# A change to a kernel

A Trainium2 kernel in raw Bass. Each change is traced through the code before it is run; then its result is given, and at the end why.

## The inputs

From the reference program:

~~~python
D_MODEL = 1024
BATCH = 1
SEQ = 512
DEPTH = 2
MIX_WIDTH = D_MODEL
MLA_HEADS = 8
MLA_NOPE_DIM = 64
MLA_ROPE_DIM = 32
MLA_V_DIM = 64
MLA_Q_LORA = 384
MLA_KV_LORA = 256
MLA_WIDTH = MLA_HEADS * MLA_V_DIM
ROPE_THETA = 10000.0
Q_BLOCK = 128
CONV_CH = MIX_WIDTH - MLA_WIDTH
CONV_GROUPS = 8
CONV_K = 31
IN_COLS = MLA_Q_LORA + MLA_KV_LORA + MLA_ROPE_DIM + 2 * CONV_CH
D_FF = 2816
FFN_CONV_K = 3
EPS = 1e-6
N_MIXERS = 2
N_SSD_LAYERS = (DEPTH + 1) // 2
N_HGRN_LAYERS = DEPTH // 2
SSD_EXPAND = 2
SSD_D_INNER = SSD_EXPAND * D_MODEL
SSD_HEAD_DIM = 64
SSD_N_HEADS = SSD_D_INNER // SSD_HEAD_DIM
SSD_N_GROUPS = 4
SSD_HEADS_PER_GROUP = SSD_N_HEADS // SSD_N_GROUPS
SSD_D_STATE = 128
SSD_CONV_WIDTH = 4
SSD_CHUNK = 128
SSD_BC_DIM = SSD_N_GROUPS * SSD_D_STATE
SSD_CONV_DIM = SSD_D_INNER + 2 * SSD_BC_DIM
SSD_IN_DIM = SSD_D_INNER + SSD_CONV_DIM + SSD_N_HEADS
HGRN_EXPAND = 128
HGRN_N_HEADS = D_MODEL // HGRN_EXPAND
HGRN_HEAD_V = D_MODEL // HGRN_N_HEADS
def setup_inputs(seed=0):
    out = dict(first_inputs(seed))
    for name, value in second_inputs(seed + 1).items():
        if name != "x":
            out[name + "_2"] = value
    return out
def setup_inputs(seed=0):
    import zlib
    import numpy as np
    out = dict(_drawn_inputs(seed))
    spreads = {}
    factors = {'g_mix': 8.0,
     'g_q': 8.0,
     'g_kv': 8.0,
     'b_dw_conv': 4.575,
     'g_conv_ln': 8.0,
     'b_conv_ln': 8.0,
     'g_ffn': 4.776,
     'b_dw_ffn': 4.981,
     'g_final': 2.945,
     'ssd_conv_b_2': 6.57,
     'ssd_d_2': 8.0,
     'ssd_norm_w_2': 8.0,
     'hgrn_norm_w_2': 8.0}
    for name, (base, spread) in spreads.items():
        noise = np.random.default_rng([zlib.crc32(name.encode()), seed]).standard_normal(out[name].shape)
        drawn = base * np.exp(spread * noise) if base else spread * noise
        out[name] = __import__('jax').numpy.asarray(drawn.astype(out[name].dtype))
    for name, factor in factors.items():
        out[name] = (out[name] * factor).astype(out[name].dtype)
    return out
~~~

## The kernel

This version passes the check below. Parts that the changes do not touch are left out, as marked.

~~~python
import math
from contextlib import ExitStack
import numpy as np
import concourse.bass as bass
from concourse import mybir
F32 = mybir.dt.float32
F32R = mybir.dt.float32r
I32 = mybir.dt.int32
U8 = mybir.dt.uint8
ALU = mybir.AluOpType
ACT = mybir.ActivationFunctionType
AX = mybir.AxisListType.X
P = 128
S = 512
TT = S // P
D = 1024
KD = D // P
DEPTH = 2
HEADS, NOPE, ROPE, VDIM = 8, 64, 32, 64
QK = NOPE + ROPE
Q_LORA, KV_LORA = 384, 256
KQ, KKV = Q_LORA // P, KV_LORA // P
CONV_CH, CONV_K = 512, 31
CT = CONV_CH // P
# ... lines 25 to 30 left out
BLK = 8 * P
R = 4
# ... lines 33 to 64 left out
C_NW = C_DS + DI // P
C_LG = C_NW + DI // P
C_LB = C_LG + 4 * KD
C_LOW = C_LB + 4 * KD
C_HN = C_LOW + HH
NPRM = C_HN + 1
# ... lines 71 to 82 stand in the diff
LBLK = W_IN + W_KV + W_UQ + W_O + W_UP + W_DN
O_KV = W_IN
O_UQ = O_KV + W_KV
O_WO = O_UQ + W_UQ
O_UP = O_WO + W_O
O_DN = O_UP + W_UP
assert LBLK % R == 0 and O_UP % R == 0 and O_WO % R == 0
NB1 = DEPTH * LBLK
assert NB1 % R == 0
# ... lines 92 to 119 left out
TILES = [(0, "dt")] + [(0, c) for c in CONV_T]
# ... lines 121 to 134 left out
def program(nc, xT, wts, prm_d, pos_d, ident_d, tri_d, lev_d, pT, out):
    es = ExitStack()
    with es:
        def sem(name):
            return es.enter_context(nc.semaphore(name))
        top = [16512]
        def at(name, shape, dt=F32, off=None):
            size = int(np.prod(shape[1:])) * mybir.dt.size(dt)
            if off is None:
                off = top[0]
                top[0] += (size + 31) // 32 * 32
            return nc.alloc_sbuf_tensor_at(name, shape, dt, offset=off), off
        w_raw, _ = at("w_raw", [P, R, BLK])
        w_hi, _ = at("w_hi", [P, R, BLK], F32R)
        w_lo, _ = at("w_lo", [P, R, BLK], F32R)
        xres, _ = at("xres", [P, KD, S])
        x_hi, o_xhi = at("x_hi", [P, KD, S], F32R)
        x_lo, o_xlo = at("x_lo", [P, KD, S], F32R)
        ident, _ = at("ident", [P, P])
        ones, _ = at("ones", [P, P])
        rope_cs, o_rope = at("rope_cs", [P, S])
        rstd, _ = at("rstd", [P, S])
# ... lines 157 to 175 stand in the diff
        p_t, _ = at("p_t", [P, 2, TT, S], F32, o_xlo)
# ... lines 177 to 182 stand in the diff
        kvf, _ = at("kvf", [P, KKV, S], F32, o_uhi)
        cqf, _ = at("cqf", [P, KQ, S], F32, o_uhi + 2 * 2048)
        cq_hi, _ = at("cq_hi", [P, KQ, S], F32R)
        cq_lo, _ = at("cq_lo", [P, KQ, S], F32R)
        kv_hi, _ = at("kv_hi", [P, KKV, S], F32R)
        kv_lo, _ = at("kv_lo", [P, KKV, S], F32R)
        mrow, _ = at("mrow", [P, 2, S], F32R, o_uhi)
        ptmp, _ = at("ptmp", [P, 2, S], F32, o_uhi + 10240)
        q_hi, o_qhi = at("q_hi", [P, 2, S], F32R)
        q_lo, _ = at("q_lo", [P, 2, S], F32R)
        a_sb, _ = at("a_sb", [P, S], F32, o_qhi)
        g_sb, _ = at("g_sb", [P, S], F32, o_qhi + 2048)
        sg_sb, _ = at("sg_sb", [P, S], F32, o_qhi + 4096)
        qf, _ = at("qf", [P, S])
        wtmp, _ = at("wtmp", [P, S], F32, o_yc + 3 * 2048)
        krlo, _ = at("krlo", [P, S], F32R, o_qhi + 6144)
        mixer_end = top[0]
        top[0] = big
        f_hi, _ = at("f_hi", [P, FT, S], F32R)
        f_lo, _ = at("f_lo", [P, FT, S], F32R)
        xn, _ = at("xn", [P, 2, S])
        yz0, _ = at("yz0", [P, 2, S], F32, o_sq)
        yz1, _ = at("yz1", [P, 1, S])
        yz2, _ = at("yz2", [P, 1, S], F32, o_ssum)
        yz = [(yz0[:, 0, :], yz0[:, 1, :]), (yz1[:, 0, :], yz2[:, 0, :])]
        sgz, _ = at("sgz", [P, S], F32, o_root)
        ffn_end = top[0]
        top[0] = big
        y, o_y = at("y", [P, DI // P, S])
        xs, o_work = at("xs", [P, 2, GT, S])
        xdt, _ = at("xdt", [P, TT, GT * P])
        wx, _ = at("wx", [P, TT - 1, GT * P])
        hst, _ = at("hst", [P, TT - 1, GT * P])
        bT, _ = at("bT", [P, S])
        cT, _ = at("cT", [P, 2, S])
        b_l, _ = at("b_l", [P, TT - 1, P])
        cb, _ = at("cb", [P, S])
        seg, _ = at("seg", [P, 2, S])
        ctu, _ = at("ctu", [P, 2, S - P])
        cs, _ = at("cs", [P, S])
        cs_hi, _ = at("cs_hi", [P, S], F32R)
        cs_lo, _ = at("cs_lo", [P, S], F32R)
        csT, _ = at("csT", [P, TT, SH])
        dtT, _ = at("dtT", [P, TT, SH])
        w_t, _ = at("w_t", [P, TT, SH])
        dec, _ = at("dec", [P, TT, SH])
        cend, _ = at("cend", [P, TT, SH], F32, o_y + 4 * 2048)
        ident_r, _ = at("ident_r", [P, SH], F32R)
        aex, _ = at("aex", [P, 1])
        tri, _ = at("tri", [P, P], F32, o_onr)
        ssd_end = top[0]
        dtw = [at(f"dtw{i}", [P, S], F32, o_y + (8 + i) * 2048)[0] for i in range(8)]
        y2_hi, _ = at("y2_hi", [P, 8, S], F32R, o_work)
        y2_lo, _ = at("y2_lo", [P, 8, S], F32R, o_work + 16384)
        top[0] = big
        a_hi, _ = at("a_hi", [P, HF, S], F32R)
        a_lo, _ = at("a_lo", [P, HF, S], F32R)
        rl, _ = at("rl", [P, 2, S])
        sqf, _ = at("sqf", [P, 2, S])
        pf, _ = at("pf", [P, KP, S])
        p_hi, _ = at("p_hi", [P, KP, S], F32R)
        p_lo, _ = at("p_lo", [P, KP, S], F32R)
        sgp, _ = at("sgp", [P, 2, S])
        mlp_end = top[0]
        top[0] = big
        xg_hi, _ = at("xg_hi", [P, KD, S], F32R)
        xg_lo, _ = at("xg_lo", [P, KD, S], F32R)
        o_hi, o_lo = x_hi, x_lo
        qT, _ = at("qT", [P, S])
        sk, _ = at("sk", [P, S])
        kw, _ = at("kw", [P, 2, S])
        qw, _ = at("qw", [P, 2, S])
        fch, _ = at("fch", [P, 2, 2 * S])
        vT, _ = at("vT", [P, S])
        vt, _ = at("vt", [P, TT, P])
        sgh, _ = at("sgh", [P, 2, S])
        dg, _ = at("dg", [P, TT, P])
        offd, _ = at("offd", [P, 2, 384])
        osq, _ = at("osq", [P, S])
        ov, _ = at("ov", [P, S])
        rn, _ = at("rn", [P, S])
        lev, _ = at("lev", [P, DIAG, P], I32)
# ... lines 265 to 267 left out
        ps = [es.enter_context(nc.psum_tensor(f"ps{i}", [P, S], F32)) for i in range(8)]
# ... lines 269 to 277 left out
        x_split = sem("x_split")
        x_sq = sem("x_sq")
        sq_used = sem("sq_used")
        sum_ready = sem("sum_ready")
        stat_ready = sem("stat_ready")
# ... lines 283 to 294 left out
        ot_done, o_round, o_split = sem("ot_done"), sem("o_round"), sem("o_split")
        tap = sem("tap")
        u1_ready, ptap, pconv_done = sem("u1_ready"), sem("ptap"), sem("pconv_done")
        yc_ready, ln_ready, u_ready, u_round, u_split = (sem("yc_ready"), sem("ln_ready"),
                                                                 sem("u_ready"), sem("u_round"), sem("u_split"))
# ... lines 300 to 355 left out
        def _(pool):
            def split(n):
# ... lines 358 to 361 left out
                nc.gpsimd.tensor_scalar(w_hi[:, s, :], w_raw[:, s, :], 1.0, 0.0, ALU.mult, ALU.add).then_inc(w_rounded[s], 1)
# ... lines 363 to 365 left out
            def conv_steps(l):
                c, pc, done = POOL_CH, l * LPC + PL, l * (2 * CONV_K - 2)
                y1 = yconv[:, c, :]
                def scaled(k):
                    w = prm[:, pc + L_CW + c * CONV_K + k, :]
                    if k == 0:
                        pool.wait_ge(u1_ready, l + 1)
                        ins = nc.gpsimd.tensor_scalar(y1, upad[:, c, k:k + S], w, prm[:, pc + L_CB + c, :], ALU.mult, ALU.add)
                    else:
                        if k >= 3:
                            pool.wait_ge(ptap, done + 2 * k - 2)
                        ins = nc.gpsimd.tensor_scalar(ptmp[:, k % 2, :], upad[:, c, k:k + S], w, None, ALU.mult)
                    ins.then_inc(ptap, 1)
                def added(k):
                    pool.wait_ge(ptap, done + 2 * k)
                    nc.gpsimd.tensor_tensor(y1, y1, ptmp[:, k % 2, :],
                                            ALU.add).then_inc(ptap if k < CONV_K - 1 else pconv_done, 1)
                scaled(0)
                scaled(1)
                yield
                for k in range(2, CONV_K):
                    scaled(k)
                    added(k - 1)
                    yield
                added(CONV_K - 1)
                yield
# ... lines 392 to 397 stand in the diff
            for n in range(DEPTH * LBLK, NBLK):
                split(n)
        @block.tensor
        def _(pe):
            def block_in(n):
                s = n[1] % R
                pe.wait_ge(w_split[s], n[0] + (n[1] // R + 1))
                return s
            passed = [R - 1]
            def three(out, whi, wlo, xhi, xlo, first, last):
                mm = nc.tensor.matmul(out, whi, xhi, start=first, stop=False)
                if passed:
                    mm.then_inc(w_used[passed.pop(0)], 1)
                mm = nc.tensor.matmul(out, whi, xlo, start=False, stop=False)
                if passed:
                    mm.then_inc(w_used[passed.pop(0)], 1)
                return nc.tensor.matmul(out, wlo, xhi, start=False, stop=last)
# ... lines 415 to 418 left out
            def stat(out, l, k):
                pe.wait_ge(sum_ready, l * 6 + (k + 1))
                nc.tensor.matmul(out, ones[:, :], ssum[:, :], start=True, stop=True).then_inc(stat_ready, 1)
            def row_stat(out, l, k, extra=None):
                pe.wait_ge(sum_ready, l * 6 + (k + 1))
                for tt in range(TT):
                    c = slice(tt * P, (tt + 1) * P)
                    mm = nc.tensor.matmul(out[:, tt:tt + 1], (root if k <= 0 else ssum)[:, c], ones[:, 0:1], start=True,
                                          stop=extra is None)
                    if extra is not None:
                        mm = nc.tensor.matmul(out[:, tt:tt + 1], root[:, c], ecol[:, extra, :], start=False, stop=True)
                mm.then_inc(stat_ready, 1)
            def row_factor(out, n):
                pe.wait_ge(root_used, n + 2)
                for tt in range(TT):
                    mm = nc.tensor.matmul(out[:, tt * P:(tt + 1) * P], rowm[:, 1, tt:tt + 1].to_broadcast([P, P]), ident[:, :],
                                          start=True, stop=True)
                mm.then_inc(factor_ready, 1)
# ... lines 437 to 440 left out
            with pe.Fori(0, DEPTH) as l:
                lb = l * (LBLK // R)
                entered = {}
                for t, kt in IN_STEPS:
# ... lines 445 to 449 left out
                    if t < 2:
                        pe.wait_ge(x_split, l * 2 * KD + (kt + 1))
# ... lines 452 to 467 left out
                    if t == T_KR:
                        pe.wait_ge(kvn_ready, l * KKV + KKV)
# ... lines 470 to 473 left out
                pe.wait_ge(kv_split, l * KKV + KKV)
# ... lines 475 to 481 left out
                def query(h):
                    bank(0, l * BU[0] + 1)
                    s = block_in((lb, O_UQ + h // 2))
                    for kt in range(KQ):
                        c = (h % 2) * Q_LORA + kt * P
                        mm = three(ps[0][:, :], w_hi[:, s, c:c + P], w_lo[:, s, c:c + P],
                                   cq_hi[:, kt, :], cq_lo[:, kt, :], kt == 0, kt == KQ - 1)
                    mm.then_inc(acc_ready, 1)
                    if h % 2:
                        passed.append(s)
# ... lines 492 to 501 left out
                def coarse(h, qt):
                    n = 4 * h + qt
                    if qt == 0:
                        pe.wait_ge(q_round, l * HEADS + (h + 1))
                    if n == 0:
                        for b in (1, 2):
                            pe.wait_ge(acc_free[b], l * BU[b] + 1 + uses[b])
                        pe.wait_ge(k_split, l * HEADS + HEADS)
                        pe.wait_ge(kr_split, l * 2 + 2)
                    if n >= 2:
                        pe.wait_ge(max_ready, l * 32 + (n - 1))
                    nc.tensor.matmul(ps[1 + n % 2][:, :], q_hi[:, h % 2, qt * P:(qt + 1) * P], k_hi[:, h, :],
                                     start=True, stop=True).then_inc(top_done, 1)
                def max_row(h):
                    pe.wait_ge(max_ready, l * 32 + (4 * h + 4))
                    nc.tensor.transpose(ps[1][0:TT, 0:P], negmax[:, h % 2, :], ident[:, :]).then_inc(mt_done, 1)
                def scores(h, kt):
                    n = 4 * h + kt
                    if kt == 0:
                        pe.wait_ge(q_split, l * HEADS + (h + 1))
                        pe.wait_ge(shift_ready, l * HEADS + (h + 1))
                    if n < 2:
                        pe.wait_ge(v_ready, l * TT + TT - n)
                    else:
                        pe.wait_ge(exp_done, l * 32 + (n - 1))
                    c = slice(kt * P, (kt + 1) * P)
                    out = ps[3 + kt % 2][:, :]
                    three(out, k_hi[:, h, c], k_lo[:, h, c], q_hi[:, h % 2, :], q_lo[:, h % 2, :], True, False)
                    nc.tensor.matmul(out, ones_r[:, :], mrow[:, h % 2, :], start=False, stop=True).then_inc(sc_ready, 1)
                def weighted(h, qt):
                    if qt == 0:
                        pe.wait_ge(exp_done, l * 32 + (4 * h + 4))
                        if h == 0:
                            pe.wait_ge(v_ones, l + 1)
                        else:
                            pe.wait_ge(o_read, l * HEADS + h)
                    for kt in range(TT):
                        mm = nc.tensor.matmul(ps[5][:, qt * VW:(qt + 1) * VW], p_t[:, h % 2, kt, qt * P:(qt + 1) * P],
                                              v_sb[:, kt, h, :], start=kt == 0, stop=kt == TT - 1)
                    if qt == TT - 1:
                        mm.then_inc(pv_done, 1)
                def turned(p):
                    bank(0, l * BU[0] + 1)
                    pe.wait_ge(o_read, l * HEADS + 2 * p + 2)
                    for qt in range(TT):
                        mm = nc.tensor.transpose(ps[0][:, qt * P:(qt + 1) * P], o_sb[:, p % 2, qt, :], ident[:, :])
                    mm.then_inc(ot_done, 1)
                pe.wait_ge(cq_split, l * KQ + KQ)
                query(0)
                values(0)
                values(1)
                coarse(0, 0)
# ... lines 554 to 566 stand in the diff
                            for c in [next(ahead, None)]:
                                if c:
                                    coarse(*c)
                        if h:
                            weighted(h - 1, kt)
                        if kt == 0 or not h:
                            for c in [next(ahead, None)]:
                                if c:
# ... lines 575 to 613 stand in the diff
                for j in range(3):
                    bank(j, l * BU[j] + 1)
                    first_up.append(block_in((lb, O_UP + j)))
                for kt in range(KD):
                    pe.wait_ge(x_split, l * 2 * KD + (KD + kt + 1))
                    for j, s in enumerate(first_up):
                        mm = three(ps[j][:, :], w_hi[:, s, kt * P:(kt + 1) * P], w_lo[:, s, kt * P:(kt + 1) * P],
                                   x_hi[:, kt, :], x_lo[:, kt, :], kt == 0, kt == KD - 1)
                        if kt == KD - 1:
                            mm.then_inc(acc_ready, 1)
                            passed.append(s)
                bank(3, l * BU[3] + 1)
                s = block_in((lb, O_UP + 3))
                for kt in range(KD):
                    mm = three(ps[3][:, :], w_hi[:, s, kt * P:(kt + 1) * P], w_lo[:, s, kt * P:(kt + 1) * P],
                               x_hi[:, kt, :], x_lo[:, kt, :], kt == 0, kt == KD - 1)
                mm.then_inc(acc_ready, 1)
                passed.append(s)
                with pe.Fori(1, FT // 2) as i:
                    for j in range(4):
                        pe.wait_ge(acc_free[j], l * BU[j] + i + uses[j])
                        s = block_in((lb + i, O_UP + j))
# ... lines 636 to 682 left out
            def provisional(k):
                pe.wait_ge(t_new, 4 * k + 1)
                nc.tensor.matmul(ps[4][:, :], half_mean[:, :], ssum[:, :], start=True, stop=True).then_inc(mean_done, 1)
# ... lines 686 to 745 left out
            def norm_sum(g):
                out = misc("sum", g)
                pe.wait_ge(gsum_ready, g + 1)
                nc.tensor.matmul(out[:, :], ones[:, :], ssum[:, :], start=True, stop=True).then_inc(misc_done, 1)
# ... lines 750 to 753 left out
            for kt in range(KD):
                pe.wait_ge(x_split, DEPTH * 2 * KD + KD + kt + 1)
# ... lines 756 to 761 left out
            ahead = tile_steps(TILES[3:])
# ... lines 763 to 978 left out
        def _(act):
            def rounded(m, gain):
                nc.scalar.activation(x_hi[:, m, :], xres[:, m, :], ACT.Identity, bias=0.0, scale=gain).then_inc(x_round, 1)
            def square(i, n, src):
                act.wait_ge(sq_used, n if i == 0 else n - 1)
                nc.scalar.activation(sq[:, i % 2, :], src, ACT.Square).then_inc(x_sq, 1)
            NSQ = KKV + KQ + CT + 2 * KD
# ... lines 986 to 998 left out
            with act.Fori(0, DEPTH) as l:
                lq = l * NSQ + KD
                lr = l * 5
                pc = l * LPC + PL
                def sqrt(bank, k, n, bias, widen=1):
                    act.wait_ge(stat_ready, l * 6 + (k + (2 if k >= 3 else 1)))
                    act.wait_ge(root_used, lr + (k + 1))
                    nc.scalar.activation(rowm[:, 0, :], bank[:, 0:TT], ACT.Sqrt, bias=bias, scale=widen / n).then_inc(root_ready, 1)
# ... lines 1007 to 1014 left out
                def sigmoid(c):
                    act.wait_ge(gate_ready, l * CT + (c + 1))
# ... lines 1017 to 1028 left out
                act.wait_ge(kvn_ready, l * KKV + KKV)
# ... lines 1030 to 1036 left out
                act.wait_ge(cqn_ready, l * KQ + KQ)
# ... lines 1038 to 1054 left out
                    act.wait_ge(sc_ready, l * 36 + (tt + 1))
                    nc.scalar.activation(v_sb[:, tt, :, 0:VDIM], ps[4 - tt % 2][:, :].rearrange("p (h d) -> p h d", h=HEADS),
                                         ACT.Copy).then_inc(v_ready, 1)
                def shift(h):
                    act.wait_ge(mt_done, l * HEADS + (h + 1))
                    for qt in range(TT):
# ... lines 1061 to 1066 stand in the diff
                    values(tt)
                act.wait_ge(mrow_zero, l + 1)
                shift(0)
                query_round(1)
                for h in range(HEADS):
                    if h >= 2:
                        act.wait_ge(pv_done, l * HEADS + (h - 1))
                    for kt in range(TT):
                        act.wait_ge(sc_ready, l * 36 + (TT + 4 * h + kt + 1))
                        nc.scalar.activation(p_t[:, h % 2, kt, :], ps[3 + kt % 2][:, :], ACT.Exp).then_inc(exp_done, 1)
                        if kt == 2 and h >= 3 and h % 2:
# ... lines 1078 to 1093 stand in the diff
                                         bias=prm[:, pc + (L_LB + c), :]).then_inc(u_ready, 1)
                    act.wait_ge(u_ready, l * CT + (c + 1))
                    nc.scalar.activation(u_hi[:, c, :], yconv[:, c, :], ACT.Copy).then_inc(u_round, 1)
                for m in range(KD):
                    act.wait_ge(x_new, l * 2 * KD + (m + 1))
                    square(m, lq + (KKV + KQ + CT + m), xres[:, m, :])
                sqrt(ps[4], 4, D, epsc[:, :])
# ... lines 1101 to 1124 left out
            act.wait_ge(stat_ready, DEPTH * 6 + 1)
            act.wait_ge(root_used, DEPTH * 5 + 1)
            nc.scalar.activation(rowm[:, 0, :], ps[4][:, 0:TT], ACT.Sqrt, bias=epsc[:, :], scale=1.0 / D).then_inc(root_ready, 1)
# ... lines 1128 to 1168 left out
            def norm_root(g):
                n = MISC_AT[("sum", g, 0)]
                act.wait_ge(misc_done, n + 1)
                AC.activation(root[:, :], ps[6 + n % 2][:, :], ACT.Sqrt, bias=eps2[:, :], scale=1.0 / (GT * P)).then_inc(root2_ready, 1)
# ... lines 1173 to 1245 left out
            def layer_norm(k):
# ... lines 1247 to 1252 left out
                AC.activation(row[:, 3, :], row[:, 2, :], ACT.Sqrt, bias=eps2[:, :]).then_inc(root2_ready, 1)
# ... lines 1254 to 1301 left out
            def query(h):
                act.wait_ge(acc_ready, X_H + 4 * h + 2)
                if h:
                    act.wait_ge(hd_done, h)
                AC.activation(qT[:, :], ps[1][:, :], ACT.Copy).then_inc(q2_ready, 1)
# ... lines 1307 to 1309 left out
            def recurrence(h):
# ... lines 1311 to 1337 left out
                AC.activation(root[:, :], ps[5][:, :], ACT.Sqrt, bias=eps2[:, :], scale=1.0 / P).then_inc(root2_ready, 1)
# ... lines 1339 to 1348 left out
        def _(dve):
            V = nc.vector
            def split_x(m, n, gain):
                dve.wait_ge(x_round, n + 1)
                V.scalar_tensor_tensor(x_lo[:, m, :], xres[:, m, :], gain, x_hi[:, m, :].bitcast(F32), ALU.mult,
                                       ALU.subtract).then_inc(x_split, 1)
            def add_square(i, last, n, sums, acc=ssum):
                dve.drain()
                dve.wait_ge(x_sq, n + 1)
                if i == 0:
                    if not (isinstance(sums, int) and sums == 0):
                        dve.wait_ge(stat_ready, sums)
                    ins = V.tensor_copy(acc[:, :], sq[:, i % 2, :])
                else:
                    ins = V.tensor_tensor(acc[:, :], acc[:, :], sq[:, i % 2, :], ALU.add)
                ins.then_inc(sq_used, 1)
                if last:
                    dve.drain().then_inc(sum_ready, 1)
            NSQ = KKV + KQ + CT + 2 * KD
# ... lines 1368 to 1417 left out
            with dve.Fori(0, DEPTH) as l:
                la = l * A_ALL
                lq = l * NSQ + KD
# ... lines 1421 to 1429 left out
                nstep = [0]
                PER = CONV_K + 1
                def conv(n):
                    for _ in range(n):
                        i, k = divmod(nstep[0], PER)
                        if i == len(CONV_BY_DVE):
                            return
                        c = CONV_BY_DVE[i]
                        done = l * PER * len(CONV_BY_DVE) + nstep[0]
                        a, w = ps[6 + k % 2][:, :], prm[:, pc + (L_CW + c * CONV_K + k), :] if k < CONV_K else None
                        if k < 2 and i:
                            dve.wait_ge(tap, done - 1)
                        if k == 0:
                            ins = V.tensor_scalar(a, upad[:, c, k:k + S], w, prm[:, pc + (L_CB + c), :], ALU.mult, ALU.add)
                        elif k == 1:
                            ins = V.tensor_scalar(a, upad[:, c, k:k + S], w, None, ALU.mult)
                        elif k < CONV_K:
                            dve.wait_ge(tap, done - 1)
                            ins = V.scalar_tensor_tensor(a if k < CONV_K - 1 else yconv[:, c, :], upad[:, c, k:k + S], w, a,
                                                         ALU.mult, ALU.add)
                        else:
                            dve.wait_ge(tap, done)
                            ins = V.tensor_tensor(yconv[:, c, :], yconv[:, c, :], a, ALU.add)
                        ins.then_inc(tap, 1)
                        nstep[0] += 1
                def gated(c):
                    dve.wait_ge(sig_ready, l * CT + (c + 1))
# ... lines 1457 to 1494 left out
                for i in range(KKV):
                    dve.wait_ge(kv_round, l * KKV + (i + 1))
# ... lines 1497 to 1509 left out
                V.tensor_tensor(qf[64:128, :], qf[64:128, :], a_sb[64:128, :], ALU.add).then_inc(kr_ready, 1)
# ... lines 1511 to 1518 left out
                for i in range(KQ):
                    dve.wait_ge(cq_round, l * KQ + (i + 1))
# ... lines 1521 to 1531 left out
                for h in range(HEADS):
                    dve.wait_ge(k_round, l * HEADS + (h + 1))
                    r0, b = (h % 2) * 64, K_BANK[h // 2]
                    ins = V.tensor_tensor(k_lo[0:64, h, :], ps[b][r0:r0 + 64, :], k_hi[0:64, h, :].bitcast(F32), ALU.subtract)
# ... lines 1536 to 1538 left out
                def query(h):
                    dve.drain()
                    acc(A_Q + h)
                    V.tensor_tensor(qf[:, :], ps[0][:, :], rope_cs[:, :], ALU.mult).then_inc(qf_ready, 1)
                    dve.drain().then_inc(acc_free[0], 1)
                def query_split(h):
                    dve.wait_ge(q_round, l * HEADS + (h + 1))
                    V.tensor_tensor(q_lo[:, h % 2, :], qf[:, :], q_hi[:, h % 2, :].bitcast(F32),
                                    ALU.subtract).then_inc(q_split, 1)
                def row_max(h, qt):
                    n = 4 * h + qt
                    dve.wait_ge(top_done, l * 32 + (n + 1))
                    V.tensor_reduce(negmax[:, h % 2, qt:qt + 1], ps[1 + n % 2][:, :], AX, ALU.max, negate=True).then_inc(max_ready, 1)
                def o_part(h):
                    dve.wait_ge(pv_done, l * HEADS + (h + 1))
                    o = ps[5][:, 0:TT * VW].rearrange("p (t c) -> p t c", t=TT)
                    V.reciprocal(rowinv[:, :].unsqueeze(2), o[:, :, VDIM:])
                    dve.drain()
                    V.tensor_tensor(o_sb[:, h // 2 % 2, :, (h % 2) * VDIM:(h % 2 + 1) * VDIM], o[:, :, 0:VDIM],
                                    rowinv[:, :].unsqueeze(2).to_broadcast([P, TT, VDIM]), ALU.mult).then_inc(o_read, 1)
                def o_lo_part(p):
                    dve.wait_ge(o_round, l * 4 + (p + 1))
                    V.tensor_tensor(k_lo[:, 2 * p, :], ps[0][:, :], k_hi[:, 2 * p, :].bitcast(F32),
                                    ALU.subtract).then_inc(o_split, 1)
                    dve.drain().then_inc(acc_free[0], 1)
                query(0)
                conv(2)
                query_split(0)
                for qt in range(TT):
                    row_max(0, qt)
                conv(1)
# ... lines 1570 to 1617 stand in the diff
                                    ALU.subtract).then_inc(u_split, 1)
                def residual(m, b, index, n, gain, sqn, sums, total=ssum):
                    acc(index)
                    ins = V.tensor_tensor(xres[:, m, :], ps[b][:, :], xres[:, m, :], ALU.add)
                    ins.then_inc(x_new, 1)
                    if b < 4:
# ... lines 1624 to 1627 left out
                for m in range(KD):
                    residual(m, W_O_BANK[m], A_WO + m, None, None, lq + (KKV + KQ + CT + m), l * 6 + 5)
                inverse(4)
                dve.wait_ge(factor_ready, l * 5 + 5)
                def normal(m):
                    if m >= 2:
                        dve.wait_ge(x_split, l * 2 * KD + (KD + m - 1))
# ... lines 1635 to 1637 left out
                for m in range(KD):
# ... lines 1639 to 1641 left out
                    V.tensor_tensor(x_lo[:, m, :], xn[:, m % 2, :], x_hi[:, m, :].bitcast(F32), ALU.subtract).then_inc(x_split, 1)
# ... lines 1643 to 1648 left out
                for i in range(FT):
                    b = 2 * (i % 2)
                    for z in range(2):
# ... lines 1652 to 1654 left out
                        V.scalar_tensor_tensor(yv[:, 1:S], ps[b + z][:, 0:S - 1], prm[:, pc + (L_FW + f * 3), :], yv[:, 1:S],
                                               ALU.mult, ALU.add).then_inc(side, 1)
                    if i:
                        gated_product(i - 1)
                    for z in (1, 0):
# ... lines 1660 to 1662 left out
                        V.scalar_tensor_tensor(yv[:, 0:S - 1], ps[b + z][:, 1:S], prm[:, pc + (L_FW + 2 + f * 3), :],
                                               yv[:, 0:S - 1], ALU.mult, ALU.add).then_inc(yg_ready if z == 0 else acc_free[b + 1], 1)
# ... lines 1665 to 1675 left out
            for m in range(KD + 1):
# ... lines 1677 to 1679 left out
                if m:
                    dve.wait_ge(x_round, (DEPTH * 2 + 1) * KD + m)
                    V.tensor_tensor(x_lo[:, m - 1, :], xres[:, m - 1, :], x_hi[:, m - 1, :].bitcast(F32),
                                    ALU.subtract).then_inc(x_split, 1)
# ... lines 1684 to 1696 left out
            def conv_sides(g, c):
# ... lines 1698 to 1700 left out
                for back in range(1, SCONV):
                    ins = V.scalar_tensor_tensor(d[:, back:], ps[b][:, 0:S - back], prm[:, col + SCONV - 1 - back, :], d[:, back:],
# ... lines 1703 to 1708 left out
            V.tensor_scalar(w[0], ps[0][0:SH, :], prm[0:SH, C_DTB, :], None, ALU.add).then_inc(acc_free[0], 1)
# ... lines 1710 to 1713 left out
            V.tensor_scalar(w[2], w[1], 1.0, None, ALU.add).then_inc(small_dve, 1)
# ... lines 1715 to 1755 left out
            def pair(g, p):
# ... lines 1757 to 1759 left out
                V.scalar_tensor_tensor(xs[:, g % 2, p, :], xs[:, g % 2, p, :], prm[:, C_DS + n, :], ps[4 + p % 2][:, :],
                                       ALU.mult, ALU.add).then_inc(y_read, 1)
                dve.drain()
                V.tensor_tensor(y[:, n, :], xs[:, g % 2, p, :], y[:, n, :], ALU.mult).then_inc(yz_ready, 1)
            def add_squares(g, p):
                dve.wait_ge(lsq_ready, GT * g + p + 1)
                if p == 1:
                    V.tensor_tensor(ssum[:, :], sq[:, 0, :], sq[:, 1, :], ALU.add).then_inc(lsq_used, 1)
                    dve.drain().then_inc(lsq_used, 1)
                else:
                    V.tensor_tensor(ssum[:, :], ssum[:, :], sq[:, p % 2, :], ALU.add).then_inc(lsq_used, 1)
# ... lines 1771 to 1791 left out
            for g in range(GROUPS):
# ... lines 1793 to 1810 left out
                for c in (1, 2):
# ... lines 1812 to 1817 left out
                    V.tensor_tensor(hst[:, c, :], hst[:, c, :], ps[6 + n % 2][:, :], ALU.add).then_inc(h_ready, 1)
# ... lines 1819 to 1845 left out
            def add_centred(k, index, scale):
                H = KD // 2
                for m in range(H):
                    add_to(m, index, scale)
                    if m:
                        ins = V.tensor_tensor(ssum[:, :], ssum[:, :] if m > 1 else xres[:, 0, :], xres[:, m, :], ALU.add)
# ... lines 1852 to 1859 left out
                def add_in(m):
                    ins = V.tensor_tensor(ssum[:, :], ssum[:, :] if m > 1 else xres[:, 0, :], xres[:, m, :], ALU.add)
# ... lines 1862 to 1864 left out
                    V.tensor_tensor(root[:, :], root[:, :] if m > 1 else sq[:, 0, :], sq[:, m % 2, :],
                                    ALU.add).then_inc(lsq_used, 1)
# ... lines 1867 to 1872 left out
                for m in range(H, KD):
                    dve.wait_ge(acc_ready, index + m + 1)
                    V.tensor_tensor(xres[:, m, :], xres[:, m, :], ps[m % 4][:, :], ALU.add).then_inc(xc_ready, 1)
# ... lines 1876 to 1878 left out
            def layer_norm(k):
# ... lines 1880 to 1890 left out
                def scaled(m):
                    V.scalar_tensor_tensor(xres[:, m, :], xres[:, m, :], prm[:, C_LG + k * KD + m, :], ps[4][:, :], ALU.mult, ALU.mult)
                def low(m):
                    dve.wait_ge(ln_ready2, k * 2 * KD + m + 1)
                    V.scalar_tensor_tensor(x_lo[:, m, :], xres[:, m, :], prm[:, C_LB + k * KD + m, :],
                                           x_hi[:, m, :].bitcast(F32), ALU.add, ALU.subtract).then_inc(x2_split, 1)
# ... lines 1897 to 1899 left out
                for m in range(KD):
                    dve.drain()
                    V.scalar_tensor_tensor(xres[:, m, :], ps[5][:, :], prm[:, C_LG + k * KD + m, :], xres[:, m, :], ALU.mult,
                                           ALU.add).then_inc(lnu_ready, 1)
# ... lines 1904 to 1934 left out
            def gate(L):
                dve.drain()
                dve.wait_ge(ln_ready2, (2 * L + 2) * 2 * KD)
                for m in range(KD):
# ... lines 1939 to 1942 left out
                    ins = V.tensor_tensor(xres[:, m, :], xres[:, m, :], sgp[:, m % 2, :], ALU.add)
# ... lines 1944 to 2061 left out
def lay_out(ins):
# ... lines 2063 to 2065 left out
    for l in range(DEPTH):
# ... lines 2067 to 2082 left out
        wo = tiles_of(ins["w_o"][l])
        wo = np.concatenate([wo[m, 4 * half:4 * half + 4] for half, m0 in W_O_ORDER for m in (m0, m0 + 1)])
# ... lines 2085 to 2110 left out
    stream.append(blocks_of(tiles_of(np.concatenate(parts, axis=1)).reshape(-1, P, P), 8))
# ... lines 2112 to 2172 left out
~~~

## The check

Each version is built for the chip and then run in the instruction-level simulator with its race detector on. The run must end, and the outputs must be finite and agree with the reference within bounds. A version can fail by a data race, a semaphore race, a deadlock, NaN or inf, wrong values, a read of memory that it has not written, or a refusal by the build. The simulator fills memory that was never written with NaN and refuses most reads of bytes that still belong to an earlier tile. The race detector takes semaphore waits and drains, with what follows from them, as order. Queue order serves between TensorE's matmuls and transposes, except in the row-tile case below; on another engine it does not order a compute instruction's write after an earlier compute instruction's read, whatever the distance. It also counts as data races, when nothing orders them, two engines on one PSUM bank and 32-partition quadrant, reads included; two matmuls from different row tiles of one tiling mode into one bank and quadrant; and two Pool instructions in which different Q7 cores both read or both write the same 16 partitions, the cores being counted from each operand's start partition. A wait on an engine's compute instruction covers its earlier compute instructions. Most reads of SBUF or PSUM bytes last written under another tensor's name are refused, padding included.

## Change 1, to the kernel above

~~~diff
--- before.py
+++ after.py
@@ -71,12 +71,12 @@
 IN_ORDER = ["a0", "g0", "a1", "g1", "kv0", "kv1", "q0", "q1", "q2", "kr", "a2", "g2", "a3", "g3"]
 T_KV, T_Q, T_KR = 4, 6, 9
 W_O_ORDER = [(0, 0), (0, 2), (0, 4), (1, 0), (1, 2), (1, 4), (0, 6), (1, 6)]
-W_O_BANK = [0, 1, 2, 3, 4, 5, 0, 1]
+W_O_BANK = [1, 2, 3, 4, 0, 5, 1, 2]
 VW = VDIM + 1
 K_BANK = [2, 3, 5, 1]
 POOL_CH = 2
 CONV_BY_DVE = [0, 1, 3]
-POOL_TAPS = {15: 3, 17: 12, 18: 9, 19: 7}
+POOL_TAPS = {15: 3, 17: 4, 19: 24}
 W_IN, W_KV, W_UQ, W_O, W_UP, W_DN = 14, 2, 4, 8, 2 * FT, 24
 IN_STEPS = ([(0, 0), (0, 1), (0, 2), (1, 0), (1, 1), (0, 3), (1, 2), (1, 3)]
             + [(t, kt) for kt in range(4, KD) for t in (0, 1)] + [(t, kt) for t in range(2, W_IN) for kt in range(KD)])
@@ -157,19 +157,19 @@
         root, o_root = at("root", [P, S])
         ssum, o_ssum = at("ssum", [P, S])
         sq, o_sq = at("sq", [P, 2, S])
+        ones_r, o_onr = at("ones_r", [P, P], F32R)
         prm, _ = at("prm", [P, NPRM, 1])
-        epsc, _ = at("epsc", [P, 1])
-        turn, _ = at("turn", [P, 1])
         negmax, _ = at("negmax", [P, 2, TT])
         rowinv, _ = at("rowinv", [P, TT])
-        ones_r, o_onr = at("ones_r", [P, P], F32R)
-        eps2, _ = at("eps2", [P, 1])
+        consts, _ = at("consts", [P, 4])
+        epsc, turn, eps2 = consts[:, 0:1], consts[:, 1:2], consts[:, 2:3]
         half_mean, _ = at("half_mean", [P, P], F32, o_rope)
         row, _ = at("row", [P, 6, TT], F32, o_rope + 512)
         lbt, o_lbt = at("lbt", [P, 3, HH])
         rowm, _ = at("rowm", [P, 2, TT], F32, o_lbt)
         ecol, _ = at("ecol", [P, 2, 1], F32, o_lbt + 32)
         ebias, _ = at("ebias", [P, 2, 1], F32, o_lbt + 64)
+        top[0] = (top[0] + 127) // 128 * 128
         big = top[0]
         v_sb, _ = at("v_sb", [P, TT, HEADS, VW], F32, o_xhi)
         o_sb, _ = at("o_sb", [P, 2, TT, P], F32, o_xhi + TT * HEADS * VW * 4)
@@ -177,6 +177,7 @@
         k_hi, _ = at("k_hi", [P, HEADS, S], F32R)
         k_lo, _ = at("k_lo", [P, HEADS, S], F32R)
         upad, _ = at("upad", [P, CT, S + 2 * CPAD])
+        top[0] = (top[0] + 127) // 128 * 128
         yconv, o_yc = at("yconv", [P, CT, S])
         u_hi, o_uhi = at("u_hi", [P, CT, S], F32R)
         u_lo, _ = at("u_lo", [P, CT, S], F32R)
@@ -392,6 +393,8 @@
             for l in range(DEPTH):
                 steps = conv_steps(l)
                 for n in range(LBLK):
+                    if l == 0 and n == 2:
+                        pool.wait_ge(x_split, KD)
                     split(l * LBLK + n)
                     for _ in range(POOL_TAPS.get(n, 0)):
                         next(steps)
@@ -554,13 +557,13 @@
                 coarse(0, 1)
                 values(2)
                 coarse(0, 2)
+                coarse(0, 3)
                 values(3)
                 passed += [s0, s1]
-                coarse(0, 3)
+                max_row(0)
                 query(1)
-                max_row(0)
-                for h in range(HEADS):
-                    ahead = iter([(h + 1, qt) for qt in range(TT)] if h + 1 < HEADS else [])
+                for h in range(HEADS - 1):
+                    ahead = iter([(h + 1, qt) for qt in range(TT)])
                     for kt in range(TT):
                         scores(h, kt)
                         if kt:
@@ -575,39 +578,56 @@
                                     coarse(*c)
                         if kt == 1 and h >= 3 and h % 2:
                             turned(h // 2 - 1)
-                    if h + 1 < HEADS:
-                        max_row(h + 1)
+                    max_row(h + 1)
                     if h + 2 < HEADS:
                         query(h + 2)
-                for qt in range(TT):
-                    weighted(HEADS - 1, qt)
-                turned(HEADS // 2 - 1)
-                for n, (half, m0) in enumerate(W_O_ORDER):
-                    s = block_in((lb, O_WO + n))
-                    ring = range(3) if n == 0 else range(4)
-                    for m, kts in [(m0, ring), (m0 + 1, ring)] + ([(m0, range(3, 4)), (m0 + 1, range(3, 4))] if n == 0 else []):
+                def mixed(n, ms, kts):
+                    half, m0 = W_O_ORDER[n]
+                    for m in ms:
                         b = W_O_BANK[m]
                         if half == 0 and kts[0] == 0 and b < 4:
                             bank(b, l * BU[b] + 1)
                         for kt in kts:
-                            if m == 0:
-                                if half == 0:
-                                    pe.wait_ge(o_split, l * 4 + (kt + 1))
-                                else:
-                                    pe.wait_ge(u_split, l * CT + (kt + 1))
+                            if half == 0:
+                                pe.wait_ge(o_split, l * 4 + (kt + 1))
+                            elif m == 0:
+                                pe.wait_ge(u_split, l * CT + (kt + 1))
                             c = ((m - m0) * 4 + kt) * P
                             yh, yl = (u_hi[:, kt, :], u_lo[:, kt, :]) if half else (k_hi[:, 2 * kt, :], k_lo[:, 2 * kt, :])
-                            mm = three(ps[b][:, :], w_hi[:, s, c:c + P], w_lo[:, s, c:c + P], yh, yl,
+                            mm = three(ps[b][:, :], w_hi[:, wo[n], c:c + P], w_lo[:, wo[n], c:c + P], yh, yl,
                                        half == 0 and kt == 0, half == 1 and kt == 3)
                         if half:
                             mm.then_inc(acc_ready, 1)
-                    passed.append(s)
-                    if n == 0:
-                        stat(ps[6][:, :], l, 3)
-                    if n == 1:
-                        row_stat(ps[7], l, 4)
-                    if n == 2:
-                        row_factor(ps[7], l * 5 + 3)
+                last, wo = HEADS - 1, {}
+                stat(ps[6][:, :], l, 3)
+                for kt in range(TT):
+                    if kt == 0:
+                        weighted(last - 1, 0)
+                    scores(last, kt)
+                    if kt:
+                        weighted(last - 1, kt)
+                    if kt == 1:
+                        turned(last // 2 - 1)
+                wo[0] = block_in((lb, O_WO))
+                mixed(0, [0], [0, 1])
+                for qt in range(TT):
+                    weighted(last, qt)
+                row_stat(ps[7], l, 4)
+                mixed(0, [0], [2])
+                mixed(0, [1], [0, 1, 2])
+                row_factor(ps[7], l * 5 + 3)
+                turned(HEADS // 2 - 1)
+                wo[1] = block_in((lb, O_WO + 1))
+                mixed(1, [2, 3], [0, 1, 2])
+                mixed(0, [0, 1], [3])
+                passed.append(wo[0])
+                mixed(1, [2, 3], [3])
+                passed.append(wo[1])
+                for n in range(2, len(W_O_ORDER)):
+                    wo[n] = block_in((lb, O_WO + n))
+                    m0 = W_O_ORDER[n][1]
+                    mixed(n, [m0, m0 + 1], [0, 1, 2, 3])
+                    passed.append(wo[n])
                 row_stat(ps[4], l, 5)
                 row_factor(ps[4], l * 5 + 4)
                 first_up = []
@@ -1061,6 +1081,9 @@
                         ins = nc.scalar.activation(mrow[0:TT, h % 2, qt * P:(qt + 1) * P], ps[1][0:TT, 0:P], ACT.Copy,
                                                    scale=ident[0:TT, qt:qt + 1])
                     ins.then_inc(shift_ready, 1)
+                def conv_square(c):
+                    act.wait_ge(yc_ready, l * CT + (c + 1))
+                    square(c, lq + (KKV + KQ + c), yconv[:, c, :])
                 values(0)
                 query_round(0)
                 for tt in range(1, TT):
@@ -1078,16 +1101,17 @@
                             p = h // 2 - 1
                             act.wait_ge(ot_done, l * 4 + (p + 1))
                             nc.scalar.activation(k_hi[:, 2 * p, :], ps[0][:, :], ACT.Copy).then_inc(o_round, 1)
+                            if h == HEADS - 1:
+                                conv_square(0)
                     if h + 1 < HEADS:
                         shift(h + 1)
                     if h + 2 < HEADS:
                         query_round(h + 2)
+                for c in range(1, CT):
+                    conv_square(c)
+                sqrt(ps[7], 3, CONV_CH, epsc[:, :])
                 act.wait_ge(ot_done, l * 4 + 4)
                 nc.scalar.activation(k_hi[:, HEADS - 2, :], ps[0][:, :], ACT.Copy).then_inc(o_round, 1)
-                for c in range(CT):
-                    act.wait_ge(yc_ready, l * CT + (c + 1))
-                    square(c, lq + (KKV + KQ + c), yconv[:, c, :])
-                sqrt(ps[7], 3, CONV_CH, epsc[:, :])
                 for c in range(CT):
                     act.wait_ge(ln_ready, l * CT + (c + 1))
                     nc.scalar.activation(yconv[:, c, :], yconv[:, c, :], ACT.Silu,
@@ -1570,48 +1594,53 @@
                 query(1)
                 conv(2)
                 query_split(1)
-                for h in range(HEADS):
-                    if h + 1 < HEADS:
-                        for qt in range(TT):
-                            row_max(h + 1, qt)
-                            conv(1)
-                        if h >= 3 and h % 2:
+                for h in range(HEADS - 1):
+                    for qt in range(TT):
+                        if h == HEADS - 2 and qt == 2:
+                            conv(PER * 3)
+                            assert nstep[0] == PER * len(CONV_BY_DVE)
+                            dve.drain()
+                            dve.wait_ge(stat_ready, l * 6 + 3)
+                            V.tensor_tensor(ssum[:, :], yconv[:, 0, :], yconv[:, 1, :], ALU.add)
+                        row_max(h + 1, qt)
+                        conv(1)
+                        if qt == 2 and h >= 3 and h % 2:
                             o_lo_part(h // 2 - 1)
-                        conv(3)
-                        if h:
-                            o_part(h - 1)
-                        if h + 2 < HEADS:
-                            query(h + 2)
-                            conv(2)
-                            query_split(h + 2)
-                    else:
-                        conv(1)
-                        o_lo_part(h // 2 - 1)
-                        conv(3)
+                        if h == HEADS - 2 and qt == 2:
+                            V.tensor_tensor(ssum[:, :], ssum[:, :], yconv[:, 3, :], ALU.add)
+                            dve.drain()
+                            dve.wait_ge(pconv_done, l + 1)
+                            V.tensor_tensor(ssum[:, :], ssum[:, :], yconv[:, POOL_CH, :], ALU.add).then_inc(sum_ready, 1)
+                    conv(3)
+                    if h:
                         o_part(h - 1)
-                        conv(PER * 3)
-                        assert nstep[0] == PER * len(CONV_BY_DVE)
-                        dve.drain()
-                        dve.wait_ge(stat_ready, l * 6 + 3)
-                        V.tensor_tensor(ssum[:, :], yconv[:, 0, :], yconv[:, 1, :], ALU.add)
-                        dve.drain()
-                        V.tensor_tensor(ssum[:, :], ssum[:, :], yconv[:, 3, :], ALU.add)
-                        dve.drain()
-                        dve.wait_ge(pconv_done, l + 1)
-                        V.tensor_tensor(ssum[:, :], ssum[:, :], yconv[:, POOL_CH, :], ALU.add).then_inc(sum_ready, 1)
-                o_part(HEADS - 1)
-                o_lo_part(HEADS // 2 - 1)
-                dve.wait_ge(stat_ready, l * 6 + 4)
-                for c in range(CT):
+                    if h + 2 < HEADS:
+                        query(h + 2)
+                        conv(2)
+                        query_split(h + 2)
+                def centred(c):
                     V.scalar_tensor_tensor(yconv[:, c, :], ps[6][:, :], -1.0 / CONV_CH, yconv[:, c, :], ALU.mult,
                                            ALU.add).then_inc(yc_ready, 1)
+                dve.wait_ge(stat_ready, l * 6 + 4)
+                centred(0)
+                centred(1)
+                o_lo_part(HEADS // 2 - 2)
+                o_part(HEADS - 2)
+                centred(2)
+                centred(3)
                 for c in range(CT):
                     add_square(c, c == CT - 1, lq + (KKV + KQ + c), l * 6 + 4)
+                o_part(HEADS - 1)
                 inverse(3)
                 dve.wait_ge(factor_ready, l * 5 + 4)
-                for c in range(CT):
+                def scaled(c):
                     V.scalar_tensor_tensor(yconv[:, c, :], yconv[:, c, :], prm[:, pc + (L_LG + c), :], ps[7][:, :],
                                            ALU.mult, ALU.mult).then_inc(ln_ready, 1)
+                scaled(0)
+                scaled(1)
+                o_lo_part(HEADS // 2 - 1)
+                scaled(2)
+                scaled(3)
                 for c in range(CT):
                     dve.wait_ge(u_round, l * CT + (c + 1))
                     V.tensor_tensor(u_lo[:, c, :], yconv[:, c, :], u_hi[:, c, :].bitcast(F32),
~~~

### Trace

1. The hunks, in order.
 - Tables: `W_O_BANK` becomes [1,2,3,4,0,5,1,2] and `POOL_TAPS` {15:3, 17:4, 19:24}.
 - SBUF: `ones_r` moves, `consts` replaces three one-column tensors, and two roundings to 128 are added.
 - Pool: a wait on `x_split` before block 2.
 - PE: `coarse(0, 3)` and `max_row(0)` move earlier, head 7 is peeled off, and `mixed` interleaves W_O with the attention tail (ps[0] to ps[7]).
 - ACT: `conv_square(0)` moves inside head 7 and the other squares precede the last `o_round`.
 - DVE: the `ssum` sum moves into h = 6, and `centred`, `o_part`, `o_lo_part` and `scaled` are interleaved.

2. Pool taps. `conv_steps` yields once after `scaled(1)`, 29 times for k = 2..30, and once at the end: 31. The table gives 3+4+24 = 31. The last 24 follow split(19) and precede W_O block 20. They wait only on `u1_ready` and `ptap`, neither of which needs block 20, so `pconv_done` arrives without PE passing W_O. The added `x_split >= 8` is fed by ACT rounding and DVE splits before the layer loop. The printed chain needs no block 2; the prologue is left out.

3. SBUF. `consts` costs 32 bytes where three tensors cost 96. `upad` is 4·542·4 = 8672 bytes, 96 above a multiple of 128, so its rounding adds 32; the other adds 0 to 96. Net growth is −32 to +64 bytes. `NPRM` rests on left-out lines, so the total cannot be formed. The `consts` writers are left out too. `tri` still sits on the 512 bytes of `ones_r`.

4. PE start. `coarse(0, 3)` waits `max_ready` 2, from row_max(0,1). `max_row(0)` waits 4, and DVE issues row_max(0,0..3) before query(1), so no cycle. The transpose overwrites ps[1] after row_max(0,2) has read it. coarse(1,0) reuses ps[1] after scores(0,0) has waited `shift_ready`. This closes.

5. Can `o_lo_part` at qt == 2 block DVE? At h = 3, `turned(0)` runs at kt 1 and needs `o_read` 2, from o_part(1) in iteration 2. ACT rounds after exp(3,2). Neither needs row_max(4,3). Bank 0 is then used in the same order on both sides: turned(0), query(5). The same holds for h = 5. No cycle.

6. DVE at h = 6, qt = 2. `conv(PER * 3)` ends the taps, a drain follows, `stat_ready` 3 says PE has finished with `ssum`, and `ssum = yconv0 + yconv1` is written. Next come row_max(7,2) and a conv(1) that returns at once; `h % 2` is 0, so no `o_lo_part`. Then `ssum = ssum + yconv3`. The old drain between them is gone. Is this read ordered? row_max(7,2) waits `top_done` 31. coarse(7,2) waited `max_ready` 29, from row_max(7,0), earlier than the `ssum` write, so no semaphore covers it. What separates the two is one full 512-column reduce. The Trainium skill's VectorE page says a same-engine read straight after a write may be stale, and that a semaphore or one intervening DVE op removes it. The second add also overwrites `ssum`, but no earlier DVE read of it is open: the first add reads only `yconv`, and PE's read is covered by `stat_ready`. So it is a read and write after a write, not the write-after-read case that the check refuses at any distance. The third add has an explicit drain, which covers the second's in-place read. It closes on the intervening reduce, less firmly than by a wait.

7. `stat` on ps[6]. It waits `sum_ready` 6l+4, after the drained taps. `centred` waits `stat_ready` 6l+4, which follows the final add, so its writes to `yconv` come after all three adds have read it.

8. Head 7, for a cycle. PE: stat, weighted(6,0), scores(7,0), scores(7,1), weighted(6,1), turned(2). turned(2) needs `o_read` 6, from o_part(5) at the end of DVE's h = 6. ACT after exp(7,2) rounds p = 2 and then needs `yc_ready` 1, from centred(0), which needs only the stat. DVE then takes o_lo_part(2), fed by that round, and o_part(6), fed by weighted(6,3); scores(7,3) before it needs only exp(7,1). Squares 2 and 3 need `sq_used` from add_square(0) and (1), which follow centred(3). This runs through.

9. Tail. mixed(0,[0],[0,1]) needs `o_split` 2, reached at h = 5. weighted(7) waits exp 32 and `o_read` 7. row_stat waits `sum_ready` 6l+5, produced before o_part(7). row_factor waits inverse(3), which follows o_part(7) and ACT's sqrt; sqrt now precedes the wait on `ot_done` 4, as it must, because turned(3) follows row_factor. o_lo_part(3) after scaled(1) then supplies `o_split` 4. No cycle.

10. PSUM.
 - ps[1] for m = 0: the last shift was waited by scores(7,0).
 - ps[2] for m = 1: row_max(7,3) was waited by max_row(7).
 - ps[3] and ps[4] for m = 2, 3: weighted(7,0) waited all 32 exps.
 - ps[0] for m = 4: `bank` waits o_lo_part(3).
 - ps[5] for m = 5: turned(3) waited `o_read` 8.
 - m = 6, 7 reuse ps[1] and ps[2] through `acc_free`.
 - row_stat on ps[4] waits `sum_ready` 6l+6, after residual 3.

 The groups open together are in different banks, so no `first_mm` clears another's bits (the skill's PSUM page). Completion order is m = 0..7, matching `A_WO + m`. The lines that form `BU` are left out; nothing printed contradicts the new banks.

11. Weight slots. Blocks 20 and 21 sit in slots 0 and 1 together; `passed` receives each after its last `mixed`, and the next `three` increments `w_used`. Slots 2 and 3 serve 22 and 23.

12. Remaining hazards. `rowinv` is overwritten in o_part(7) after `pv_done` 8, and weighted(7,0) waited o_part(6)'s `o_read`. `scaled` reads `yconv` after the drains in `add_square`, and `x_sq` covers ACT's reads. The new sq[0] write waits `sq_used` for every earlier square.

13. Weighing. The riskiest new access is the second `ssum` add without a drain, closed by the intervening row_max(7,2) and by no open read of `ssum`. Next are the unseen `BU` and space total. No certain fault was found, so the forecast is a pass, with a data race on `ssum` as the main alternative.

Verdict before the run: it passes the check (chance of passing: 66 in 100).

### Result

The version failed with a data race.

~~~text
RaceCondition: Single-core race (core 0)
READ(ssum_60) without proper synchronization with prior op WRITE(ssum_60) which is DVE instruction #247, but this READ is only synchronized with DVE instructions through #246.
Prior Instruction I-16256 : DVE TensorTensor wait:S[stat_ready]>=R[DVE_tmp_16253] out=[dt.float32@ssum_60_set:[[512, 128], [1, 512]]] in=[dt.float32@yconv_79_set:[[2048, 128], [1, 512]], dt.float32@yconv_79_set+512:[[2048, 128], [1, 512]]] op=AluOpType.add 
Current Instruction I-16261 : DVE TensorTensor out=[dt.float32@ssum_60_set:[[512, 128], [1, 512]]] in=[dt.float32@ssum_60_set:[[512, 128], [1, 512]], dt.float32@yconv_79_set+1536:[[2048, 128], [1, 512]]] op=AluOpType.add 
~~~

## Trying a fix

The message names two DVE TensorTensor adds. Prior I-16256, DVE instruction #247, writes ssum from yconv channels 0 and 1 (offset 512); its wait is stat_ready. Current I-16261 reads ssum and yconv at offset 1536, channel 3, synchronized only through #246. Both stand in the h = HEADS - 2, qt == 2 branch. Between them run row_max(7, 2) and a conv(1) with no taps left. row_max waits top_done 32l + 31, whose coarse(7, 2) waited only max_ready 32l + 29, before the write. Step 6 traced that but let the intervening reduce serve as order. The change set this off by dropping the drain between the adds. A repair must complete the first add before the second reads; a drain directly before the second does so. The third add keeps its drain, and add_square starts with one.

~~~diff
--- before.py
+++ after.py
@@ -1608,4 +1608,5 @@
                             o_lo_part(h // 2 - 1)
                         if h == HEADS - 2 and qt == 2:
+                            dve.drain()
                             V.tensor_tensor(ssum[:, :], ssum[:, :], yconv[:, 3, :], ALU.add)
                             dve.drain()
~~~

The drain completes the first ssum write before the second add reads and overwrites ssum; the third add already has one. It waits only for earlier DVE work, changes no count or allocation, and cannot form a cross-engine cycle. The interleaved W_O tail, the moved squares and the left-out BU and prologue lines may still hide a second fault behind this one, but the printed waits close, so a pass is favoured. Chance of passing: 82 in 100.

The patched version passed the check.

The run confirms that a drain before the second add orders it after the first; the patched version was not run on a chip. The patch cures the fault by putting back the one drain between these adds that the change dropped. The sum stays inside h = 6 with row_max(7, 2) between the adds. It gives up only the freedom of the second add to start while earlier DVE work is unfinished.

## Why change 1 failed

The check takes only waits and drains as order for a read after a write on DVE; an intervening instruction does not count. Before the change, a `dve.drain()` stood between these adds.

On a chip: likely checker only. The Trainium skill's VectorE page reports that one intervening DVE op removed the stale read, and a 512-column `tensor_reduce` stands here. That is a measurement, and this pair was not run on a chip.

The trace in hindsight. Step 6 reached the exact pair, worked out that "no semaphore covers it", and then closed it on "one full 512-column reduce". It carried the VectorE page's chip measurement over to the detector. The check says that it takes semaphore waits and drains as order, and gives queue order only to TensorE. The removed `dve.drain()` in the diff, with no wait on a later DVE increment in its place, showed the failure before the run.

Step 6's contrast with a write after an earlier read was also misread: the sentence that refuses that order does not grant the opposite one. Step 13 repeats the false closure with "closed by the intervening row_max(7,2)".

The patched version passed, so the check raised nothing against the rest of the change.

To carry over. When a change replaces a drain between two dependent VectorE instructions by other VectorE work, look for a wait or drain that covers the writer itself; an intervening instruction may serve on the chip, but this check does not count it.
